# A change to a kernel

A Trainium2 kernel in Tile. Each change is traced through the code before it is run; then its result is given, and at the end why.

## The inputs

From the reference program:

~~~python
D_MODEL = 2048
BATCH = 1
SEQ = 512
DEPTH = 2
SB_HEADS = 8
SB_HEAD_DIM = 128
SB_WIDTH = SB_HEADS * SB_HEAD_DIM
POOL_WINDOWS = (2, 4, 8, 16)
POOL_GROUPS = len(POOL_WINDOWS)
POOL_WIDTH = D_MODEL - SB_WIDTH
POOL_GROUP_DIM = POOL_WIDTH // POOL_GROUPS
MIX_WIDTH = SB_WIDTH + POOL_WIDTH
EVEN_IN = 4 * SB_WIDTH + 2 * POOL_WIDTH
BLOCK_Q = 128
RWKV_HEAD_DIM = 64
RWKV_HEADS = D_MODEL // RWKV_HEAD_DIM
DECAY_LORA = 96
ICLR_LORA = 96
GN_EPS = 64e-5
L2_EPS = 1e-12
LN_EPS = 1e-5
DEEPNORM_ALPHA = (2 * DEPTH) ** 0.25
DEEPNORM_BETA = (8 * DEPTH) ** -0.25
N_EVEN = (DEPTH + 1) // 2
N_ODD = DEPTH // 2
kernel_name = "hybrid_stickbreak_pool_rwkv7"
_drawn_inputs = setup_inputs
def setup_inputs(seed: int = 0) -> dict:
    key = jax.random.key(seed)
    ks = list(jax.random.split(key, 32))
    f32 = jnp.float32
    def nrm(i, shape, scale):
        return scale * jax.random.normal(ks[i], shape, f32)
    def unif(i, shape, lo, hi):
        return jax.random.uniform(ks[i], shape, f32, lo, hi)
    D = D_MODEL
    H, N = RWKV_HEADS, RWKV_HEAD_DIM
    return {
        'x': nrm(0, (BATCH, SEQ, D), 1.0),
        'ev_w_in': nrm(1, (N_EVEN, D, EVEN_IN), D ** -0.5),
        'ev_w_pool': nrm(2, (N_EVEN, POOL_GROUPS, POOL_GROUP_DIM, POOL_GROUP_DIM), POOL_GROUP_DIM ** -0.5),
        'ev_pool_scale': 1.0 + nrm(3, (N_EVEN, POOL_WIDTH), 0.1),
        'ev_w_out': nrm(4, (N_EVEN, MIX_WIDTH, D), DEEPNORM_BETA * MIX_WIDTH ** -0.5),
        'od_mu': unif(5, (N_ODD, 6, D), 0.0, 1.0),
        'od_w_r': nrm(6, (N_ODD, D, D), D ** -0.5),
        'od_w_k': nrm(7, (N_ODD, D, D), D ** -0.5),
        'od_w_v': nrm(8, (N_ODD, D, D), D ** -0.5),
        'od_w_g': nrm(9, (N_ODD, D, D), D ** -0.5),
        'od_w0': unif(10, (N_ODD, D), -6.0, 1.0),
        'od_w1': nrm(11, (N_ODD, D, DECAY_LORA), D ** -0.5),
        'od_w2': nrm(12, (N_ODD, DECAY_LORA, D), 0.5 * DECAY_LORA ** -0.5),
        'od_a0': nrm(13, (N_ODD, D), 0.1),
        'od_a1': nrm(14, (N_ODD, D, ICLR_LORA), D ** -0.5),
        'od_a2': nrm(15, (N_ODD, ICLR_LORA, D), 0.5 * ICLR_LORA ** -0.5),
        'od_k_k': 0.85 + nrm(16, (N_ODD, D), 0.05),
        'od_k_a': 1.0 + nrm(17, (N_ODD, D), 0.05),
        'od_r_k': nrm(18, (N_ODD, H, N), 0.1),
        'od_gn_w': 1.0 + nrm(19, (N_ODD, D), 0.05),
        'od_gn_b': nrm(20, (N_ODD, D), 0.02),
        'od_w_o': nrm(21, (N_ODD, D, D), DEEPNORM_BETA * D ** -0.5),
        'ln_g': 1.0 + nrm(22, (DEPTH, D), 0.02),
        'ln_b': nrm(23, (DEPTH, D), 0.02),
    }
def setup_inputs(seed=0):
    import zlib
    import numpy as np
    out = dict(_drawn_inputs(seed))
    spreads = {}
    factors = {'ev_pool_scale': 4.506,
     'od_w1': 8.0,
     'od_w2': 8.0,
     'od_a0': 8.0,
     'od_k_k': 38.881,
     'od_k_a': 6.398,
     'od_gn_w': 7.106,
     'od_gn_b': 26.939}
    for name, (base, spread) in spreads.items():
        noise = np.random.default_rng([zlib.crc32(name.encode()), seed]).standard_normal(out[name].shape)
        drawn = base * np.exp(spread * noise) if base else spread * noise
        out[name] = __import__('jax').numpy.asarray(drawn.astype(out[name].dtype))
    for name, factor in factors.items():
        out[name] = (out[name] * factor).astype(out[name].dtype)
    return out
~~~

## The kernel

This version passes the check below. Parts that the changes do not touch are left out, as marked.

~~~python
import math
from contextlib import ExitStack
import concourse.bass as bass
import concourse.tile as tile
from concourse import mybir
from concourse.masks import make_identity
F32 = mybir.dt.float32
F32R = mybir.dt.float32r
I32 = mybir.dt.int32
AF = mybir.ActivationFunctionType
ALU = mybir.AluOpType
AX = mybir.AxisListType
PSUM = bass.MemoryType.PSUM
DRAM = bass.MemoryType.DRAM
P = 128
S = 512
D = 2048
NK = D // P
NT = S // P
# ... lines 20 to 24 left out
class Kernel:
    def __init__(self, ctx, tc, ins, out):
        self.ctx, self.tc, self.nc = ctx, tc, tc.nc
        self.i = ins
        self.out = out
    def setup(self):
        nc, tc, ctx = self.nc, self.tc, self.ctx
        self.cst = ctx.enter_context(tc.tile_pool(name="cst", bufs=1))
        self.dram = ctx.enter_context(tc.tile_pool(name="dram", bufs=1, space=DRAM))
        self.lctx = ctx.enter_context(ExitStack())
        self.open_pools()
        c = self.cst
        ident = self.ident = c.tile([P, P], F32, name="ident")
        make_identity(nc, ident)
    def open_pools(self):
# ... lines 40 to 42 left out
        self.psa = self.ps_ctx.enter_context(tc.tile_pool(name="psa", bufs=4, space=PSUM))
        self.wctx = self.ctx.enter_context(ExitStack())
        self.wp = self.wctx.enter_context(tc.tile_pool(name="wp", bufs=3))
    def run(self):
# ... lines 47 to 50 left out
        x1_ctx = self.ctx.enter_context(ExitStack())
        xp = x1_ctx.enter_context(tc.tile_pool(name="x1", bufs=1))
        x1 = [xp.tile([P, S + 1], F32, name=f"x1_{k}") for k in range(NK)]
        for k in range(NK):
            nc.gpsimd.memset(x1[k][:, 0:1], 0.0)
        self.layer0_out(mixed, xhat_d, x1)
        mix_ctx.close()
        self.layer1(x1, x1_ctx)
        self.open_pools()
        self.layer1_out(xhat_d)
    def vectors(self):
        nc, i = self.nc, self.i
        rows = [
            ("psc", i["ev_pool_scale"]), ("mu", i["od_mu"]), ("w0", i["od_w0"]), ("a0", i["od_a0"]),
            ("kk", i["od_k_k"]), ("ka", i["od_k_a"]), ("rk", i["od_r_k"]), ("gw", i["od_gn_w"]),
# ... lines 66 to 68 left out
        for n, ap in rows:
            sh = ap.shape
# ... lines 71 to 76 left out
            flat.append((n, f, f.shape[0]))
        groups, cur, used = [], [], 0
        for n, f, r in flat:
            if used + r > P:
                groups.append((cur, used))
                cur, used = [], 0
            cur.append((n, f, used, r))
            used += r
        groups.append((cur, used))
        self.vec = {}
        with self.tc.tile_pool(name="vecs", bufs=len(groups)) as vp:
            for gi, (g, used) in enumerate(groups):
# ... lines 89 to 91 left out
                pt = self.psa.tile([P, 512], F32, tag="a", name=f"vps{gi}")
                nc.tensor.transpose(pt[:, :used], t[:used, :], self.ident[:used, :used])
                v = self.cst.tile([P, used], F32, name=f"vec{gi}")
                nc.vector.tensor_copy(v, pt[:, :used])
                for n, f, at, r in g:
                    self.vec[n] = v[:, at:at + r]
    def split(self, hi, lo, src):
        self.nc.scalar.copy(hi, src)
        self.nc.vector.tensor_sub(lo, src, hi.bitcast(F32))
    def mm3(self, ps, ah, al, bh, bl, start, stop):
        mm = self.nc.tensor.matmul
        mm(ps, ah, bh, start=start, stop=False)
        mm(ps, ah, bl, start=False, stop=False)
        mm(ps, al, bh, start=False, stop=stop)
    def wunit(self, ap, a, b, pool=None, bufs=None):
        pool = pool or self.wp
        raw = self.wp.tile([P, 1024], F32, tag="wraw", name="wraw", bufs=3)[:, :a * b].rearrange("p (a b) -> p a b", a=a)
        self.nc.sync.dma_start(raw, ap)
        kw = {"bufs": bufs} if bufs else {}
        hi = pool.tile([P, 1024], F32R, tag="whi", name="whi", **kw)[:, :a * b].rearrange("p (a b) -> p a b", a=a)
        lo = pool.tile([P, 1024], F32R, tag="wlo", name="wlo", **kw)[:, :a * b].rearrange("p (a b) -> p a b", a=a)
        self.split(hi, lo, raw)
        return hi, lo
    def gemm_a(self, W, c0, xs, evac, kblocks=NK, pool=None):
        ps = [self.psg.tile([P, S], F32, tag="g", name=f"ga{n}") for n in range(2)]
        for k0 in range(0, kblocks, 4):
            hi, lo = self.wunit(W[k0 * P:(k0 + 4) * P, c0:c0 + 256].rearrange("(k p) n -> p k n", p=P), 4, 256)
            for kk in range(4):
                k = k0 + kk
                for n in range(2):
                    self.mm3(ps[n], hi[:, kk, n * P:(n + 1) * P], lo[:, kk, n * P:(n + 1) * P],
                             xs[k][:, 0, :], xs[k][:, 1, :], k == 0, k == kblocks - 1)
        for n in range(2):
            evac(n, ps[n])
    def rsqrt(self, pool, v, eps, n, name, rows=P):
        nc = self.nc
        x = pool.tile([rows, n], F32, tag="rsx", name=f"rsx{name}")
        nc.vector.tensor_scalar(x, v, eps, None, ALU.add)
        yi = pool.tile([rows, n], I32, tag="rsi", name=f"rsi{name}")
        nc.vector.tensor_scalar(yi, x.bitcast(I32), 1, None, ALU.arith_shift_right)
        nc.vector.tensor_scalar(yi, yi, -1, 0x5F3759DF, ALU.mult, ALU.add)
# ... lines 133 to 139 stand in the diff
            nc.vector.tensor_mul(y, src, t)
            src = y
        return y
    def layer0(self):
        nc, tc, i = self.nc, self.tc, self.i
        x = i["x"][0]
        W = i["ev_w_in"][0]
        xs_ctx = ExitStack()
        xp = xs_ctx.enter_context(tc.tile_pool(name="x0", bufs=1))
        xs = [xp.tile([P, 2, S], F32R, name=f"x0_{k}") for k in range(NK)]
        with tc.tile_pool(name="xload", bufs=2) as lp:
            for c in range(4):
                xc = lp.tile([P, NT, 512], F32, tag="xc", name="xc")
                nc.sync.dma_start(xc, x[:, c * 512:(c + 1) * 512].rearrange("(t p) d -> p t d", p=P))
                for kk in range(4):
                    pt = self.psa.tile([P, S], F32, tag="a", name="xT")
                    for t in range(NT):
                        nc.tensor.transpose(pt[:, t * P:(t + 1) * P], xc[:, t, kk * P:(kk + 1) * P], self.ident)
                    k = c * 4 + kk
                    self.split(xs[k][:, 0, :], xs[k][:, 1, :], pt)
# ... lines 160 to 162 left out
        op = o_ctx.enter_context(tc.tile_pool(name="o0", bufs=1))
        oh = [op.tile([P, S], F32, name=f"oh{h}") for h in range(8)]
        with ExitStack() as actx:
            self.attention(actx, W, xs, oh)
        mp = mixp_ctx.enter_context(tc.tile_pool(name="mix0", bufs=1, side="right"))
        mixed = [mp.tile([P, 2, S], F32R, name=f"mixed{k}") for k in range(NK)]
        with tc.tile_pool(name="ga", bufs=2) as gp:
            for hp in range(4):
                self.gemm_a(W, 3072 + hp * 256, xs,
                            lambda n, ps: self.gate(gp, ps, oh[2 * hp + n], mixed[2 * hp + n]))
        o_ctx.close()
        with ExitStack() as pctx:
            self.pool_and_gates(pctx, W, xs, mixed)
        xs_ctx.close()
        return mixed, mixp_ctx
    def attention(self, ctx, W, xs, oh):
        nc, tc = self.nc, self.tc
        cp = ctx.enter_context(tc.tile_pool(name="attc", bufs=1))
        ap = ctx.enter_context(tc.tile_pool(name="att", bufs=1))
        nc.scalar.preload_act_table_set("natural_log_exp_and_others")
        msk = cp.tile([P, P], F32, name="msk")
        nc.gpsimd.memset(msk, 1.0)
        nc.gpsimd.affine_select(msk, msk, [[1, P]], ALU.is_gt, 0.0, base=0, channel_multiplier=-1)
        tmp = cp.tile([P, P], F32, name="atmp")
        tri = cp.tile([P, P], F32R, name="tri")
        ones = cp.tile([P, P], F32R, name="ones")
        mbig = cp.tile([P, P], F32R, name="mbig")
        idr = cp.tile([P, P], F32R, name="idr")
        tmp2 = cp.tile([P, P], F32, name="atmp2")
# ... lines 192 to 195 left out
        nc.vector.tensor_scalar(mbig, msk, -1.0, -BIG, ALU.add, ALU.mult)
        nc.vector.tensor_copy(idr, self.ident)
        off = [0, 512, 896, 1152]
        width = [512, 384, 256, 128]
        bank = [0, 1, 2, 2]
# ... lines 201 to 203 left out
        TOT = 1280
        qscale = float(128 ** -0.5)
        for hp in range(4):
            q, k, vT = {}, {}, {}
            def ev_q(n, ps):
                t = q[n] = ap.tile([P, 2, S], F32R, tag="q", name="q", bufs=2)
                nc.scalar.activation(t[:, 0, :], ps, AF.Copy, scale=qscale)
                nc.vector.scalar_tensor_tensor(t[:, 1, :], ps, qscale, t[:, 0, :].bitcast(F32), ALU.mult, ALU.subtract)
            def ev_k(n, ps):
                t = k[n] = ap.tile([P, 2, S], F32R, tag="k", name="k", bufs=2)
                self.split(t[:, 0, :], t[:, 1, :], ps)
            def ev_v(n, ps):
                t = vT[n] = ap.tile([P, S], F32, tag="vT", name="vT", bufs=2)
                nc.scalar.copy(t, ps)
            self.gemm_a(W, hp * 256, xs, ev_q)
            self.gemm_a(W, 1024 + hp * 256, xs, ev_k)
            self.gemm_a(W, 2048 + hp * 256, xs, ev_v)
            for n in range(2):
                self.head(ap, q[n], k[n], vT[n], oh[hp * 2 + n], msk, tri, ones, mbig, idr,
                          off, width, bank, bcol, boff, bw, TOT)
    def head(self, ap, q, k, vT, o, msk, tri, ones, mbig, idr, off, width, bank, bcol, boff, bw, TOT):
        nc = self.nc
        mm = nc.tensor.matmul
        vt = self.psa.tile([P, S], F32, tag="a", name="vt")
        for s in range(4):
            nc.tensor.transpose(vt[:, s * P:(s + 1) * P], vT[:, s * P:(s + 1) * P], self.ident)
# ... lines 230 to 243 left out
        nc.scalar.activation(e, e, AF.Exp, scale=-1.0)
        nc.scalar.activation(e, e, AF.Ln, bias=1.0)
# ... lines 246 to 251 left out
        for s in range(3, -1, -1):
            zz = inc[bank[s]][:, bcol[s]:bcol[s] + width[s]]
            for s2 in range(s, 4):
                c0 = (s2 - s) * P
# ... lines 256 to 264 left out
        wh = ap.tile([P, 2, TOT], F32R, tag="sh", name="wh")
        self.split(wh[:, 0, :], wh[:, 1, :], w)
        po = self.psa.tile([P, S], F32, tag="a", name="po")
# ... lines 268 to 271 left out
        nc.scalar.activation(o, po, AF.Copy, scale=0.5)
# ... lines 273 to 275 left out
        nc.scalar.activation(th, ps, AF.Tanh, scale=0.5)
# ... lines 277 to 279 left out
    def pool_and_gates(self, ctx, W, xs, mixed):
# ... lines 281 to 287 left out
        PAD = 16
        for g in range(4):
            win = 2 << g
            pd = {}
            def ev_u(n, ps):
                a = ap.tile([P, PAD + S], F32, tag="pa", name="pa")
                b = ap.tile([P, PAD + S], F32, tag="pb", name="pb")
                cc = ap.tile([P, PAD + S], F32, tag="pc", name="pc")
                nc.gpsimd.memset(a[:, :PAD], 0.0)
                nc.scalar.copy(a[:, PAD:], ps)
                src, dst, sh = a, b, 1
                while sh < win:
                    lo = 2 * sh - 1
                    nc.vector.tensor_add(dst[:, lo:], src[:, lo:], src[:, lo - sh:PAD + S - sh])
                    src, dst = dst, (cc if dst is b else b)
# ... lines 303 to 309 left out
            wh, wl = self.wunit(self.i["ev_w_pool"][0, g].rearrange("(k p) n -> p k n", p=P), 2, 256)
# ... lines 311 to 320 left out
    def proj_ln(self, ctx, W, mixed, residual, after):
        nc, tc = self.nc, self.tc
        sp = ctx.enter_context(tc.tile_pool(name="lns", bufs=1))
        rp = ctx.enter_context(tc.tile_pool(name="wres", bufs=1))
        st = [sp.tile([P, D], F32, name=f"s{t}") for t in range(NT)]
        stats = [sp.tile([P, 8, 6], F32, name=f"st{t}") for t in range(NT)]
        def unit(c0, k0, nk, w, pool=None, bufs=None):
# ... lines 328 to 337 left out
        for c0, wd in ((0, 512), (512, 512), (1024, 512), (1536, 256)):
            nk = 1024 // wd
            ps = [self.psg.tile([P, 512], F32, tag="g", name=f"gb{t}")[:, :wd] for t in range(NT)]
            for k0 in range(0, NK, nk):
# ... lines 342 to 346 left out
                else:
                    for t in range(NT):
                        for kk in range(nk):
                            mms(ps[t], t, k0 + kk, w, kk)
                        evac(t, c0, wd, ps[t])
        ws = [unit(1792, k0, 4, 256, rp, NK // 4) for k0 in range(0, NK, 4)]
        for t in range(NT):
            ps = self.psg.tile([P, 512], F32, tag="g", name="gb")[:, :256]
            for k in range(NK):
# ... lines 356 to 360 left out
            after(t, st[t], mv[:, 0:1], rstd)
    def mm3b(self, ps, ah, al, bh, bl, start, stop):
        mm = self.nc.tensor.matmul
        mm(ps, ah, bh, start=start, stop=False)
        mm(ps, al, bh, start=False, stop=False)
        mm(ps, ah, bl, start=False, stop=stop)
    def layer0_out(self, mixed, xhat_d, x1):
        nc, tc = self.nc, self.tc
        x = self.i["x"][0]
        with ExitStack() as ctx:
            xr = ctx.enter_context(tc.tile_pool(name="xres", bufs=2))
            hp = ctx.enter_context(tc.tile_pool(name="xhat", bufs=1))
            xh = {}
            def residual(t, c0, w):
                r = xr.tile([P, 512], F32, tag="xr", name="xr")[:, :w]
                nc.sync.dma_start(r, x[t * P:(t + 1) * P, c0:c0 + w])
                return r
            def after(t, sf, mean, rstd):
                nc.vector.tensor_scalar(sf, sf, mean, rstd, ALU.subtract, ALU.mult)
                nc.sync.dma_start(xhat_d[t * P:(t + 1) * P, :], sf)
                xh[t] = sf
                for c in range(4):
                    pt = self.psa.tile([P, 512], F32, tag="a", name="x1ps")
                    for kk in range(4):
                        k = c * 4 + kk
                        nc.tensor.transpose(pt[:, kk * P:(kk + 1) * P], sf[:, k * P:(k + 1) * P], self.ident)
                    for kk in range(4):
                        k = c * 4 + kk
                        dst = x1[k][:, 1 + t * P:1 + (t + 1) * P]
                        g, b = self.vec["lg"][:, k:k + 1], self.vec["lb"][:, k:k + 1]
                        if kk % 2:
                            nc.scalar.activation(dst, pt[:, kk * P:(kk + 1) * P], AF.Identity, scale=g, bias=b)
                        else:
                            nc.vector.tensor_scalar(dst, pt[:, kk * P:(kk + 1) * P], g, b, ALU.mult, ALU.add)
            self.proj_ln(ctx, self.i["ev_w_out"][0], mixed, residual, after)
    def consts1(self, cp, tp, xp):
        nc = self.nc
        f = lambda n, w=P: tp.tile([P, w], F32, name="c1" + n)
        mk = self.mk = cp.tile([P, P], F32, name="mk")
        nc.gpsimd.memset(mk, 1.0)
        nc.gpsimd.affine_select(mk[:64, :64], mk[:64, :64], [[1, 64]], ALU.is_gt, 0.0, base=0, channel_multiplier=-1)
        nc.gpsimd.affine_select(mk[:64, 64:], mk[:64, 64:], [[1, 64]], ALU.is_ge, 0.0, base=0, channel_multiplier=-1)
        nc.vector.tensor_copy(mk[64:, :], mk[:64, :])
# ... lines 404 to 410 left out
        self.md = cp.tile([P, 64], F32, name="md")
        self.m1 = cp.tile([P, 64], F32, name="m1")
        self.m2 = cp.tile([P, 64], F32, name="m2")
        nc.vector.tensor_copy(self.md, t16)
        nc.vector.tensor_sub(self.m1, t32, t16)
        nc.vector.tensor_scalar(self.m2, t32, -1.0, 1.0, ALU.mult, ALU.add)
        self.hm = cp.tile([P, 2], F32, name="hm")
# ... lines 418 to 423 left out
        self.qm = cp.tile([P, 2], F32, name="qm")
# ... lines 425 to 427 left out
        bo = f("bo")
        nc.gpsimd.memset(bo, 0.0)
        nc.gpsimd.memset(bo[:64, :64], 1.0)
        nc.gpsimd.memset(bo[64:, 64:], 1.0)
        self.bo = cp.tile([P, P], F32R, name="bor")
        nc.vector.tensor_copy(self.bo, bo)
        sel = f("sel", 512)
        nc.gpsimd.memset(sel, 0.0)
        for half in range(2):
            v = sel[64 * half:64 * half + 64].rearrange("p (a b) -> p a b", b=32)
            nc.gpsimd.affine_select(v, v, [[-2, 16], [1, 32]], ALU.not_equal, 1.0, base=-half, channel_multiplier=0)
        self.sel = xp.tile([P, 16, 32], F32R, name="selr")
        nc.vector.tensor_copy(self.sel.rearrange("p a b -> p (a b)"), sel)
# ... lines 441 to 459 stand in the diff
        return out
    def layer1(self, x1, x1_ctx):
        nc, tc, i = self.nc, self.tc, self.i
        dr = self.dram
        r_d = dr.tile([16, P, S], F32, name="r_d")
# ... lines 465 to 490 stand in the diff
            spill(k_d, n, p, ps)
            sq = tp.tile([P, S], F32, tag="sp", name="sq", bufs=2)
            nc.scalar.activation(sq, ps, AF.Square, scale=self.vec["kk"][:, p:p + 1])
            sr = tp.tile([P, 2, S], F32R, tag="sqr", name="sqr", bufs=1)
            self.split(sr[:, 0, :], sr[:, 1, :], sq)
            for j in range(2):
                nc.tensor.matmul(ss[:32, :], self.sel[:, p, :], sr[:, j, :], start=p == 0 and j == 0, stop=p == 15 and j == 1)
        for c in range(8):
            self.gemm_a(i["od_w_k"][0], c * 256, m, lambda n, ps: ev_k(c, n, ps))
        sm = tp.tile([32, S], F32, tag="sp", name="ssm", bufs=2)
        nc.vector.tensor_scalar(sm, ss[:32, :], 1e-30, None, ALU.max)
        rn = self.rsqrt(tp, sm, 0.0, S, "kk", rows=32)
        nc.vector.tensor_scalar(rn, rn, 1.0 / L2_EPS, None, ALU.min)
# ... lines 504 to 510 stand in the diff
                for kk in range(8):
                    k = k0 + kk
                    self.mm3(ps, wh[:, kk, :], wl[:, kk, :], m[k][:, 0, :], m[k][:, 1, :], k == 0, k == NK - 1)
            h = hid[nm] = hp.tile([96, 2, S], F32R, name="hid" + nm)
            if nm == "w":
                t = tp.tile([96, S], F32, tag="sp", name="th", bufs=2)
                nc.scalar.activation(t, ps, AF.Tanh)
# ... lines 518 to 524 stand in the diff
            nc.vector.scalar_tensor_tensor(th, th, 1.0, ps, ALU.add, ALU.mult)
# ... lines 526 to 549 stand in the diff
        nc.gpsimd.memset(uc.rearrange("p a b -> p (a b)")[:, ::17], 1.0)
        nd2 = tp.tile([P, 16, 32], F32, name="nd2")
        nc.gpsimd.memset(nd2, 0.0)
        sets = {}
        def vproj(p):
            ps = pv.tile([P, S], F32, tag="v", name="vps")
# ... lines 556 to 662 stand in the diff
            n1 = tp.tile([P, 8, 64], F32, tag="i1", name="n1")
            nc.gpsimd.tensor_mul(n1, N, bc(self.m1))
            n2 = tp.tile([P, 8, 64], F32, tag="i2", name="n2")
            nc.gpsimd.tensor_mul(n2, N, bc(self.m2))
            out = nd2[:, :, :16].rearrange("p t (b c) -> p c b t", b=2)
            v = nd.rearrange("p c (h b t) -> p h c b t", h=2, b=2)
            nc.vector.tensor_add(out, v[:, 0], v[:, 1])
            lt = tp.tile([P, 16, 32], F32, tag="i3", name="lt")
            nc.vector.transpose(lt.rearrange("p a b -> p (a b)"), nd2.rearrange("p a b -> p (a b)"))
            la = tp.tile([P, 16, 16], F32, tag="i4", name="la")
            nc.vector.tensor_add(la, lt[:, :, :16], lt[:, :, 16:])
            pr = tp.tile([P, 16, 16], F32, tag="i5", name="pr")
            for t in range(1, 16):
                q = pr[:, :t, :t]
                nc.vector.tensor_mul(q, uc[:, :t, :t], la[:, t, :t].unsqueeze(1).to_broadcast([P, t, t]))
                nc.vector.tensor_reduce(uc[:, :t, t], q, AX.X, ALU.add)
            dd = tp.tile([P, 2, 8, 64], F32, tag="dd", name="dd")
            for j in range(2):
                e = tp.tile([P, 16, 2, 16], F32, tag="i3", name="e")
                src = uc.rearrange("p s t -> p t s") if j == 0 else uc
                for h in range(2):
                    nc.scalar.activation(e[:, :, h, :], src, AF.Copy, scale=self.hm[:, h:h + 1])
                tb = tp.tile([P, 16, 32], F32, tag="i0", name="tb")
                nc.vector.transpose(tb.rearrange("p a b -> p (a b)"), e.rearrange("p a h b -> p (a h b)"))
                d = dd[:, j]
                for h in range(2):
                    nc.scalar.activation(d[:, :, 32 * h:32 * h + 32].rearrange("p c (b t) -> p c b t", b=2),
                                         tb[:, :, :16].rearrange("p t (b c) -> p c b t", b=2),
                                         AF.Copy, scale=self.qm[:, h:h + 1])
            D, DT = dd[:, 0], dd[:, 1]
            def prod(name, L, R):
                g = aux(name).rearrange("p (c n) -> p c n", c=8)
                for c in range(8):
                    for rows in (slice(0, 64), slice(64, 128)):
                        mm(g[rows, c, :], L[rows, c, :], R[rows, c, :], start=True, stop=True)
                return g
            q1 = tp.tile([P, 8, 64], F32, tag="i5", name="q1")
            nc.scalar.copy(q1, prod("q1", n1, DT))
            u3 = tp.tile([P, 8, 64], F32, tag="i1", name="u3")
            u3t = tp.tile([P, 8, 64], F32, tag="i3", name="u3t")
            nc.vector.tensor_add(u3t, DT, prod("c1t", D, q1))
            nc.vector.tensor_add(u3, D, prod("c1", q1, D))
# ... lines 705 to 746 stand in the diff
            nc.vector.tensor_reduce(sm, O, AX.X, ALU.add)
            nc.vector.tensor_scalar(sm, sm, 1.0 / 64, None, ALU.mult)
            nc.vector.tensor_sub(O, O, bc(sm))
            sq = tp.tile([P, 8, 64], F32, tag="pt", name="gsq")
            nc.scalar.activation(sq, O, AF.Square)
            nc.vector.tensor_reduce(sm, sq, AX.X, ALU.add)
            nc.vector.tensor_scalar(sm, sm, 1.0 / 64, None, ALU.mult)
            rs = self.rsqrt(tp, sm, GN_EPS, 8, "gn")
            nc.vector.tensor_mul(O, O, bc(rs))
            g = aux("ot")
            for t in range(4):
                nc.tensor.transpose(g[:, t * P:(t + 1) * P], s["O"][:, t].rearrange("p h n -> p (h n)"), self.ident)
# ... lines 759 to 775 stand in the diff
        nc, tc, i = self.nc, self.tc, self.i
        with ExitStack() as ctx:
            mp = ctx.enter_context(tc.tile_pool(name="mix1", bufs=1))
            cp = ctx.enter_context(tc.tile_pool(name="lnc", bufs=1))
            rp = ctx.enter_context(tc.tile_pool(name="res1", bufs=2))
            mixed = [mp.tile([P, 2, S], F32R, name=f"mixd{k}") for k in range(NK)]
            for k in range(NK):
                t = rp.tile([P, S], F32, tag="ml", name="ml")
                nc.sync.dma_start(t, self.m_d[k])
                self.split(mixed[k][:, 0, :], mixed[k][:, 1, :], t)
            bv = {}
            for n, ap in (("g0", i["ln_g"][0:1]), ("b0", i["ln_b"][0:1]), ("g1", i["ln_g"][1:2]), ("b1", i["ln_b"][1:2])):
                t = bv[n] = cp.tile([P, D], F32, name="ln" + n)
                nc.sync.dma_start(t, ap.to_broadcast([P, D]))
            def residual(t, c0, w):
                r = rp.tile([P, 512], F32, tag="xr", name="xr")[:, :w]
                nc.sync.dma_start(r, xhat_d[t * P:(t + 1) * P, c0:c0 + w])
                nc.gpsimd.tensor_mul(r, r, bv["g0"][:, c0:c0 + w])
                nc.gpsimd.tensor_add(r, r, bv["b0"][:, c0:c0 + w])
                return r
            def after(t, sf, mean, rstd):
                for c in range(4):
                    sl = slice(c * 512, c * 512 + 512)
                    nc.vector.scalar_tensor_tensor(sf[:, sl], sf[:, sl], mean, bv["g1"][:, sl], ALU.subtract, ALU.mult)
                    nc.vector.scalar_tensor_tensor(sf[:, sl], sf[:, sl], rstd, bv["b1"][:, sl], ALU.mult, ALU.add)
                    nc.sync.dma_start(self.out[0, t * P:(t + 1) * P, sl], sf[:, sl])
            self.proj_ln(ctx, i["od_w_o"][0], mixed, residual, after)
def build(tc, ins, out):
    with ExitStack() as ctx:
        k = Kernel(ctx, tc, ins, out)
        k.run()
_INS = ["x", "ev_w_in", "ev_w_pool", "ev_pool_scale", "ev_w_out", "od_mu", "od_w_r", "od_w_k", "od_w_v", "od_w_g",
        "od_w0", "od_w1", "od_w2", "od_a0", "od_a1", "od_a2", "od_k_k", "od_k_a", "od_r_k", "od_gn_w", "od_gn_b",
        "od_w_o", "ln_g", "ln_b"]
def kernel(**inputs):
# ... lines 811 to 815 left out
    for name in _INS:
        a = np.ascontiguousarray(inputs[name])
        arrays[f"in_{name}"] = a
        aps[name] = nc.dram_tensor(f"in_{name}", a.shape, mybir.dt.from_np(a.dtype), kind="ExternalInput").ap()
# ... lines 820 to 824 left out
~~~

## The check

Each version is built for the chip and then run in the instruction-level simulator with its race detector on. The run must end, and the outputs must be finite and agree with the reference within bounds. A version can fail by a data race, a semaphore race, a deadlock, NaN or inf, wrong values, a read of memory that it has not written, or a refusal by the build. The simulator fills memory that was never written with NaN and refuses most reads of bytes that still belong to an earlier tile. Tile gives a tile its slot at its first write; tiles of one tag take their slots in the order in which the code first writes them, while other ready work may be reordered; a deadlock over slots is found when the kernel is built.

## Change 1, to the kernel above

~~~diff
--- before.py
+++ after.py
@@ -133,7 +133,7 @@
         y = pool.tile([rows, n], F32, tag="rsy", name=f"rsy{name}")
         t = pool.tile([rows, n], F32, tag="rst", name=f"rst{name}")
         src = yi.bitcast(F32)
-        for _ in range(4):
+        for _ in range(3):
             nc.vector.tensor_mul(t, src, src)
             nc.vector.tensor_mul(t, t, x)
             nc.vector.tensor_scalar(t, t, -0.5, 1.5, ALU.mult, ALU.add)
@@ -441,19 +441,23 @@
         self.rst = cp.tile([P, 8, 64], F32, name="rst")
         nc.gpsimd.memset(self.rst, 1.0)
         nc.gpsimd.memset(self.rst[:, :, 0:1], 0.0)
+        self.omu = cp.tile([P, 96], F32, name="omu")
+        nc.vector.tensor_scalar(self.omu, self.vec["mu"], -1.0, 1.0, ALU.mult, ALU.add)
+        self.pcs = cp.tile([P, 16, 8], F32, name="pcs")
         self.hv = {}
         for n in ("w0", "a0", "kk", "ka"):
             t = self.hv[n] = cp.tile([P, 16], F32, name="h" + n)
             nc.vector.tensor_scalar(t, self.vec[n], 0.5, None, ALU.mult)
         t = self.hv["oka"] = cp.tile([P, 16], F32, name="oka")
         nc.vector.tensor_scalar(t, self.vec["ka"], -0.5, 1.0, ALU.mult, ALU.add)
-    def mixes(self, mp, tp, x1, xx, j):
+    def mixes(self, mp, tp, x1, j):
         nc = self.nc
         out = []
         for k in range(NK):
             t = tp.tile([P, S], F32, tag="mxf", name="mxf", bufs=2)
-            mu = self.vec["mu"][:, j * 16 + k:j * 16 + k + 1]
-            nc.vector.scalar_tensor_tensor(t, xx[k], mu, x1[k][:, 1:], ALU.mult, ALU.add)
+            c = slice(j * 16 + k, j * 16 + k + 1)
+            nc.scalar.activation(t, x1[k][:, 1:], AF.Copy, scale=self.omu[:, c])
+            nc.vector.scalar_tensor_tensor(t, x1[k][:, :S], self.vec["mu"][:, c], t, ALU.mult, ALU.add)
             m = mp.tile([P, 2, S], F32R, tag="mx", name="mx")
             self.split(m[:, 0, :], m[:, 1, :], t)
             out.append(m)
@@ -465,26 +469,26 @@
         k_d = dr.tile([16, P, S], F32, name="k_d")
         g_d = dr.tile([16, P, S], F32, name="g_d")
         rn_d = dr.tile([32, S], F32, name="rn_d")
+        ar_d = dr.tile([16, P, 1024], F32, name="ar_d")
+        bk_d = dr.tile([16, P, 1024], F32, name="bk_d")
+        bc_d = dr.tile([16, P, S], F32, name="bc_d")
         m_d = self.m_d = dr.tile([16, P, S], F32, name="m_d")
         cp = self.lctx.enter_context(tc.tile_pool(name="cst1", bufs=1, side="right"))
         mp = self.lctx.enter_context(tc.tile_pool(name="mx", bufs=16, side="right"))
-        hp = self.lctx.enter_context(tc.tile_pool(name="lora", bufs=1, side="right"))
+        hp = x1_ctx.enter_context(tc.tile_pool(name="lora", bufs=1))
         xp = x1_ctx.enter_context(tc.tile_pool(name="xx", bufs=1))
         with tc.tile_pool(name="c1tmp", bufs=1) as tp:
             self.consts1(cp, tp, xp)
-        xx = [xp.tile([P, S], F32, name=f"xx{k}") for k in range(NK)]
-        for k in range(NK):
-            nc.vector.tensor_sub(xx[k], x1[k][:, 0:S], x1[k][:, 1:S + 1])
         tp = x1_ctx.enter_context(tc.tile_pool(name="l1t", bufs=1))
         def spill(dst, n, c, ps):
             t = tp.tile([P, S], F32, tag="sp", name="spill", bufs=2)
             nc.scalar.copy(t, ps)
             nc.sync.dma_start(dst[c], t)
             return t
-        m = self.mixes(mp, tp, x1, xx, 0)
+        m = self.mixes(mp, tp, x1, 0)
         for c in range(8):
             self.gemm_a(i["od_w_r"][0], c * 256, m, lambda n, ps: spill(r_d, n, 2 * c + n, ps))
-        m = self.mixes(mp, tp, x1, xx, 2)
+        m = self.mixes(mp, tp, x1, 2)
         ss = self.psa.tile([P, S], F32, tag="a", name="ssq")
         def ev_k(c, n, ps):
             p = 2 * c + n
@@ -504,7 +508,7 @@
         nc.sync.dma_start(rn_d[:, :], rn)
         hid = {}
         for nm, j, w in (("w", 1, i["od_w1"][0]), ("a", 4, i["od_a1"][0])):
-            m = self.mixes(mp, tp, x1, xx, j)
+            m = self.mixes(mp, tp, x1, j)
             ps = self.psg.tile([P, S], F32, tag="g", name="lo")[:96, :]
             for k0 in (0, 8):
                 wh, wl = self.wunit(w[k0 * P:(k0 + 8) * P, :].rearrange("(k p) n -> p k n", p=P), 8, 96)
@@ -518,7 +522,7 @@
                 self.split(h[:, 0, :], h[:, 1, :], t)
             else:
                 self.split(h[:, 0, :], h[:, 1, :], ps)
-        m = self.mixes(mp, tp, x1, xx, 5)
+        m = self.mixes(mp, tp, x1, 5)
         def ev_g(c, n, ps):
             th = tp.tile([P, S], F32, tag="sp", name="gth", bufs=2)
             nc.scalar.activation(th, ps, AF.Tanh, scale=0.5)
@@ -526,24 +530,80 @@
             nc.sync.dma_start(g_d[2 * c + n], th)
         for c in range(8):
             self.gemm_a(i["od_w_g"][0], c * 256, m, lambda n, ps: ev_g(c, n, ps))
-        m = self.mixes(mp, tp, x1, xx, 3)
+            for p in (2 * c, 2 * c + 1):
+                self.prep(tp, p, hid, r_d, k_d, rn_d, ar_d, bk_d, bc_d)
+        m = self.mixes(mp, tp, x1, 3)
         x1_ctx.close()
         self.ps_ctx.close()
         self.wctx.close()
         with ExitStack() as sctx:
-            self.scan(sctx, m, hid, r_d, k_d, g_d, rn_d, m_d)
+            self.scan(sctx, m, ar_d, bk_d, bc_d, g_d, m_d)
         self.lctx.close()
-    def scan(self, ctx, xv, hid, r_d, k_d, g_d, rn_d, m_d):
+    def prep(self, tp, p, hid, r_d, k_d, rn_d, ar_d, bk_d, bc_d):
+        nc, i = self.nc, self.i
+        CE = math.exp(-0.5) / 2
+        T = lambda tag, name, shape=(P, S): tp.tile(list(shape), F32, tag=tag, name=name)
+        c8 = lambda t: t.rearrange("p (c t) -> p c t", c=8)
+        col = lambda v: v[:, p:p + 1]
+        r, k, rn = T("pr", "pr"), T("pk", "pk"), T("pn", "pn")
+        nc.sync.dma_start(r, r_d[p])
+        nc.sync.dma_start(k, k_d[p])
+        for h in range(2):
+            nc.sync.dma_start(rn[64 * h:64 * h + 64, :], rn_d[2 * p + h:2 * p + h + 1, :].to_broadcast([64, S]))
+        w2 = T("w2", "w2", (96, 2, P))
+        nc.sync.dma_start(w2[:, 0, :], i["od_w2"][0][:, p * P:(p + 1) * P])
+        nc.sync.dma_start(w2[:, 1, :], i["od_a2"][0][:, p * P:(p + 1) * P])
+        w2h = tp.tile([96, 2, 2, P], F32R, tag="w2h", name="w2h")
+        self.split(w2h[:, 0], w2h[:, 1], w2)
+        pre = []
+        for j, nm in enumerate("wa"):
+            ps = self.psa.tile([P, S], F32, tag="a", name="pre" + nm)
+            self.mm3(ps, w2h[:, 0, j, :], w2h[:, 1, j, :], hid[nm][:, 0, :], hid[nm][:, 1, :], True, True)
+            pre.append(ps)
+        tw, ta = T("ptw", "ptw"), T("pta", "pta")
+        nc.scalar.activation(tw, pre[0], AF.Tanh, bias=col(self.hv["w0"]), scale=0.5)
+        nc.scalar.activation(ta, pre[1], AF.Tanh, bias=col(self.hv["a0"]), scale=0.5)
+        nc.scalar.activation(tw, tw, AF.Copy, bias=1.0)
+        L = T("pL", "pL")
+        nc.vector.tensor_tensor_scan(L, self.rst.rearrange("p a b -> p (a b)"), tw, 0.0, ALU.mult, ALU.add)
+        Pi = T("pPi", "pPi", (P, 8, 65))
+        nc.gpsimd.memset(Pi[:, :, 0:1], 1.0)
+        nc.scalar.activation(Pi[:, :, 1:], c8(L), AF.Exp, scale=-CE)
+        iP = tw
+        nc.scalar.activation(iP, L, AF.Exp, scale=CE)
+        nc.gpsimd.tensor_copy(self.pcs[:, p, :].unsqueeze(2), Pi[:, :, 64:65])
+        AR, BK = T("pAR", "pAR", (P, 8, 2, 64)), T("pBK", "pBK", (P, 8, 2, 64))
+        nc.vector.scalar_tensor_tensor(rn, k, col(self.hv["kk"]), rn, ALU.mult, ALU.mult)
+        nc.vector.scalar_tensor_tensor(AR[:, :, 0, :], c8(rn), -2.0, Pi[:, :, 0:64], ALU.mult, ALU.mult)
+        nc.vector.tensor_mul(AR[:, :, 1, :], c8(r), Pi[:, :, 1:])
+        nc.sync.dma_start(ar_d[p], AR.rearrange("p a b c -> p (a b c)"))
+        nc.vector.scalar_tensor_tensor(rn, ta, 1.0, rn, ALU.add, ALU.mult)
+        nc.vector.tensor_mul(BK[:, :, 0, :], c8(rn), c8(iP))
+        nc.scalar.activation(ta, ta, AF.Identity, scale=col(self.hv["ka"]), bias=col(self.hv["oka"]))
+        nc.vector.tensor_mul(k, k, ta)
+        nc.vector.tensor_mul(BK[:, :, 1, :], c8(k), c8(iP))
+        nc.sync.dma_start(bk_d[p], BK.rearrange("p a b c -> p (a b c)"))
+        nc.vector.scalar_tensor_tensor(r, r, col(self.vec["rk"]), k, ALU.mult, ALU.mult)
+        rk = tp.tile([P, 2, S], F32R, tag="sqr", name="rkr")
+        self.split(rk[:, 0, :], rk[:, 1, :], r)
+        pb = self.psa.tile([P, S], F32, tag="a", name="pb")
+        for j in range(2):
+            nc.tensor.matmul(pb, self.bo, rk[:, j, :], start=j == 0, stop=j == 1)
+        bc = T("pL", "pbc")
+        nc.scalar.copy(bc, pb)
+        nc.sync.dma_start(bc_d[p], bc)
+    def scan(self, ctx, xv, ar_d, bk_d, bc_d, g_d, m_d):
         nc, tc, i = self.nc, self.tc, self.i
         mm = nc.tensor.matmul
-        CE = math.exp(-0.5) / 2
         pv = ctx.enter_context(tc.tile_pool(name="pv", bufs=2, space=PSUM))
-        pa = ctx.enter_context(tc.tile_pool(name="pa", bufs=3, space=PSUM))
+        pa = ctx.enter_context(tc.tile_pool(name="pa", bufs=2, space=PSUM))
+        po = ctx.enter_context(tc.tile_pool(name="po", bufs=1, space=PSUM))
         pc = ctx.enter_context(tc.tile_pool(name="pc", bufs=3, space=PSUM))
         wp = ctx.enter_context(tc.tile_pool(name="swp", bufs=2))
-        st = ctx.enter_context(tc.tile_pool(name="set", bufs=2))
+        st = ctx.enter_context(tc.tile_pool(name="set", bufs=3))
         tp = ctx.enter_context(tc.tile_pool(name="stmp", bufs=1))
         Wv = i["od_w_v"][0]
+        lo, hi = slice(0, 64), slice(64, 128)
         aux = lambda n: pa.tile([P, S], F32, tag="a", name=n)
         uc = tp.tile([P, 16, 16], F32, name="uc")
         nc.gpsimd.memset(uc, 0.0)
@@ -556,107 +616,55 @@
             for k0 in (0, 8):
                 raw = wp.tile([P, 8, P], F32, tag="wraw", name="wraw")
                 nc.sync.dma_start(raw, Wv[k0 * P:(k0 + 8) * P, p * P:(p + 1) * P].rearrange("(k p) n -> p k n", p=P))
-                hi = wp.tile([P, 8, P], F32R, tag="whi", name="whi")
-                lo = wp.tile([P, 8, P], F32R, tag="wlo", name="wlo")
-                self.split(hi, lo, raw)
+                wh = wp.tile([P, 8, P], F32R, tag="whi", name="whi")
+                wl = wp.tile([P, 8, P], F32R, tag="wlo", name="wlo")
+                self.split(wh, wl, raw)
                 for kk in range(8):
                     k = k0 + kk
-                    self.mm3(ps, hi[:, kk, :], lo[:, kk, :], xv[k][:, 0, :], xv[k][:, 1, :], k == 0, k == NK - 1)
-            vT = st.tile([P, S], F32, tag="vT", name="vT")
+                    self.mm3(ps, wh[:, kk, :], wl[:, kk, :], xv[k][:, 0, :], xv[k][:, 1, :], k == 0, k == NK - 1)
+            vT = tp.tile([P, S], F32, tag="vT", name="vT", bufs=2)
             nc.scalar.copy(vT, ps)
             sets.setdefault(p, {})["vT"] = vT
-        def prep(p):
+        def gprod(p):
             s = sets.setdefault(p, {})
-            ld = {}
-            for n, src in (("r", r_d[p]), ("k", k_d[p]), ("g", g_d[p])):
-                t = ld[n] = tp.tile([P, S], F32, tag="ld" + n, name="ld" + n)
-                nc.sync.dma_start(t, src)
-            rn = tp.tile([P, S], F32, tag="ldn", name="ldn")
-            for h in range(2):
-                nc.sync.dma_start(rn[64 * h:64 * h + 64, :], rn_d[2 * p + h:2 * p + h + 1, :].to_broadcast([64, S]))
-            r, k = ld["r"], ld["k"]
-            s["g"] = ld["g"]
-            w2 = tp.tile([96, 2, P], F32, tag="w2", name="w2")
-            nc.sync.dma_start(w2[:, 0, :], i["od_w2"][0][:, p * P:(p + 1) * P])
-            nc.sync.dma_start(w2[:, 1, :], i["od_a2"][0][:, p * P:(p + 1) * P])
-            w2h = tp.tile([96, 2, 2, P], F32R, tag="w2h", name="w2h")
-            self.split(w2h[:, 0], w2h[:, 1], w2)
-            pw, pq = aux("pw"), aux("pq")
-            for j, (nm, ps) in enumerate((("w", pw), ("a", pq))):
-                self.mm3(ps, w2h[:, 0, j, :], w2h[:, 1, j, :], hid[nm][:, 0, :], hid[nm][:, 1, :], True, True)
-            col = lambda v: v[:, p:p + 1]
-            tw = tp.tile([P, S], F32, tag="i2", name="tw")
-            nc.scalar.activation(tw, pw, AF.Tanh, bias=col(self.hv["w0"]), scale=0.5)
-            ta = tp.tile([P, S], F32, tag="i1", name="ta")
-            nc.scalar.activation(ta, pq, AF.Tanh, bias=col(self.hv["a0"]), scale=0.5)
-            nc.vector.tensor_scalar(tw, tw, 1.0, None, ALU.add)
-            L = tp.tile([P, S], F32, tag="i0", name="L")
-            nc.vector.tensor_tensor_scan(L, self.rst.rearrange("p a b -> p (a b)"), tw, 0.0, ALU.mult, ALU.add)
-            Pi = s["Pi"] = st.tile([P, 8, 65], F32, tag="Pi", name="Pi")
-            nc.gpsimd.memset(Pi[:, :, 0:1], 1.0)
-            c8 = lambda t: t.rearrange("p (c t) -> p c t", c=8)
-            nc.scalar.activation(Pi[:, :, 1:], c8(L), AF.Exp, scale=-CE)
-            iP = tw
-            nc.scalar.activation(iP, L, AF.Exp, scale=CE)
-            LE = s["LE"] = st.tile([P, 8, 2, 64], F32, tag="LE", name="LE")
-            LO = s["LO"] = st.tile([P, 8, 2, 64], F32, tag="LO", name="LO")
-            BK = tp.tile([P, 8, 2, 64], F32, tag="BK", name="BK")
-            nc.vector.scalar_tensor_tensor(rn, k, col(self.hv["kk"]), rn, ALU.mult, ALU.mult)
-            nc.vector.scalar_tensor_tensor(LE[:, :, 0, :], c8(rn), -2.0, Pi[:, :, 0:64], ALU.mult, ALU.mult)
-            nc.vector.tensor_mul(LE[:, :, 1, :], c8(r), Pi[:, :, 1:])
-            nc.sync.dma_start(LO[64:], LE[64:])
-            nc.vector.scalar_tensor_tensor(rn, ta, 1.0, rn, ALU.add, ALU.mult)
-            nc.vector.tensor_mul(BK[:, :, 0, :], c8(rn), c8(iP))
-            nc.scalar.activation(ta, ta, AF.Identity, scale=col(self.hv["ka"]), bias=col(self.hv["oka"]))
-            nc.vector.tensor_mul(k, k, ta)
-            nc.vector.tensor_mul(BK[:, :, 1, :], c8(k), c8(iP))
-            nc.vector.scalar_tensor_tensor(r, r, col(self.vec["rk"]), k, ALU.mult, ALU.mult)
-            rk = tp.tile([P, 2, S], F32R, tag="dd", name="rkr")
-            self.split(rk[:, 0, :], rk[:, 1, :], r)
-            pb = aux("pb")
-            for j in range(2):
-                mm(pb, self.bo, rk[:, j, :], start=j == 0, stop=j == 1)
-            bv = s["bv"] = st.tile([P, S], F32, tag="bv", name="bv")
-            nc.vector.tensor_mul(bv, s["vT"], pb)
-            N = tp.tile([P, 8, 64], F32, tag="N", name="N")
-            AB = s["AB"] = st.tile([64, 8, 2, 64], F32, tag="AB", name="AB")
-            mk4 = lambda rows, c0, c1: self.mk[rows, c0:c1].unsqueeze(1).to_broadcast([64, 4, c1 - c0])
-            lo, hi = slice(0, 64), slice(64, 128)
-            for odd in (1, 0):
-                rows = hi if odd else lo
+            AR = s["AR"] = st.tile([P, 8, 2, 64], F32, tag="AR", name="AR")
+            nc.sync.dma_start(AR.rearrange("p a b c -> p (a b c)"), ar_d[p])
+            BK = tp.tile([P, 8, P], F32, tag="BK", name="BK", bufs=2)
+            nc.sync.dma_start(BK.rearrange("p a b -> p (a b)"), bk_d[p])
+            N = s["N"] = tp.tile([P, 8, 64], F32, tag="N", name="N", bufs=2)
+            s["Z"] = []
+            for h, rows in ((0, lo), (1, hi)):
+                Z = st.tile([P, 8, P], F32, tag=f"Z{h}", name=f"Z{h}")
                 for b in range(2):
-                    g = aux("g")
-                    g4 = g.rearrange("p (c n) -> p c n", c=4)
+                    g = aux("g").rearrange("p (c n) -> p c n", c=4)
                     for c in range(4):
-                        cc = 4 * b + c
-                        mm(g4[:, c, :], BK[rows, cc].rearrange("p a b -> p (a b)"),
-                           LE[rows, cc].rearrange("p a b -> p (a b)"), start=True, stop=True)
-                    cs = slice(4 * b, 4 * b + 4)
-                    nc.vector.tensor_mul(N[rows, cs, :], g4[lo, :, :64], mk4(lo, 0, 64))
-                    nc.vector.tensor_mul(AB[:, cs, odd, :], g4[lo, :, 64:], mk4(lo, 64, 128))
-                    dst = LO[lo, cs] if odd else LE[hi, cs]
-                    nc.vector.tensor_mul(dst.rearrange("p c a b -> p c (a b)"), g4[hi], mk4(hi, 0, 128))
+                        mm(g[:, c, :], BK[rows, 4 * b + c, :], AR[rows, 4 * b + c].rearrange("p a b -> p (a b)"),
+                           start=True, stop=True)
+                    nc.vector.tensor_mul(Z[:, 4 * b:4 * b + 4, :], g, self.mk.unsqueeze(1).to_broadcast([P, 4, P]))
+                nc.scalar.copy(N[rows], Z[lo, :, :64])
+                s["Z"].append(Z)
             BT = s["BT"] = st.tile([P, 8, P], F32, tag="BT", name="BT")
             for b in range(2):
                 g = aux("bt")
                 for c in range(4):
-                    nc.tensor.transpose(g[:, c * P:(c + 1) * P], BK[:, 4 * b + c].rearrange("p a b -> p (a b)"), self.ident)
+                    nc.tensor.transpose(g[:, c * P:(c + 1) * P], BK[:, 4 * b + c, :], self.ident)
                 nc.scalar.copy(BT[:, 4 * b:4 * b + 4, :], g.rearrange("p (c n) -> p c n", c=4))
-            s["U"] = inverse(N)
-            RX = s["RX"] = st.tile([P, 8, 2, 64], F32, tag="RX", name="RX")
+        def vprep(p):
+            s = sets[p]
+            bv = s["bv"] = tp.tile([P, S], F32, tag="bv", name="bv", bufs=2)
+            nc.sync.dma_start(bv, bc_d[p])
+            nc.vector.tensor_mul(bv, s["vT"], bv)
             RS = s["RS"] = st.tile([P, 8, 2, 64], F32, tag="RS", name="RS")
-            nc.gpsimd.memset(RX[lo, 0, 0, :], 0.0)
-            nc.gpsimd.memset(RX[hi, 0, 1, :], 0.0)
+            nc.gpsimd.memset(RS[lo], 0.0)
             g = aux("vt")
             for t in range(4):
                 nc.tensor.transpose(g[:, t * P:(t + 1) * P], s["vT"][:, t * P:(t + 1) * P], self.ident)
             g5 = g.rearrange("p (t h n) -> p t h n", t=4, h=2)
             for par, rows in ((0, lo), (1, hi)):
-                nc.scalar.copy(RX[hi, par::2, 0, :], g5[rows, :, 0, :])
-                nc.scalar.copy(RX[lo, par::2, 1, :], g5[rows, :, 1, :])
                 nc.scalar.copy(RS[hi, par::2], g5[rows])
-        def inverse(N):
-            U = st.tile([P, 8, 64], F32, tag="U", name="U")
+        def inverse(p):
+            N = sets[p]["N"]
+            U = sets[p]["U"] = st.tile([P, 8, 64], F32, tag="U", name="U")
             bc = lambda m: m.unsqueeze(1).to_broadcast([P, 8, 64])
             nd = tp.tile([P, 8, 64], F32, tag="i0", name="nd")
             nc.gpsimd.tensor_mul(nd, N, bc(self.md))
@@ -705,42 +713,52 @@
             q2 = tp.tile([P, 8, 64], F32, tag="i5", name="q2")
             nc.scalar.copy(q2, prod("q2", n2, u3t))
             nc.vector.tensor_add(U, u3, prod("c2", q2, u3))
-            return U
         def chain(p):
             s = sets[p]
-            lo, hi = slice(0, 64), slice(64, 128)
-            LE, LO, RX, RS, U, AB, BT, Pi = (s[n] for n in ("LE", "LO", "RX", "RS", "U", "AB", "BT", "Pi"))
+            AR, RS, U, BT, Z = (s[n] for n in ("AR", "RS", "U", "BT", "Z"))
+            half = (lo, hi)
             O = s["O"] = tp.tile([P, 4, 2, 64], F32, tag="O", name="O")
+            M = None
+            o = po.tile([P, 8, 64], F32, tag="o", name="o")
             for c in range(8):
+                pC = self.pcs[:, p, c:c + 1]
                 xa = pc.tile([P, S], F32, tag="c", name="xa")
-                mm(xa[lo, :64], LE[:, c, 0, :], RX[:, c, 0, :], start=True, stop=True)
-                mm(xa[hi, :64], LO[:, c, 0, :], RX[:, c, 1, :], start=True, stop=True)
+                for h in range(2):
+                    mm(xa[half[h], :64], Z[h][:, c, :64], RS[:, c, h, :], start=True, stop=c == 0)
+                    if c:
+                        mm(xa[half[h], :64], AR[half[h], c, 0, :], M[half[h], :], start=False, stop=True)
                 xs = tp.tile([P, 64], F32, tag="xs", name="xs", bufs=2)
                 nc.vector.tensor_copy(xs, xa[:, :64])
                 sa = pc.tile([P, S], F32, tag="c", name="sa")
-                mm(sa[lo, :64], U[lo, c, :], xs[lo, :], start=True, stop=True)
-                mm(sa[hi, :64], U[hi, c, :], xs[hi, :], start=True, stop=True)
+                for h in range(2):
+                    mm(sa[half[h], :64], U[half[h], c, :], xs[half[h], :], start=True, stop=True)
                 nc.vector.tensor_copy(RS[lo, c, 0, :], sa[lo, :64])
                 nc.scalar.copy(RS[lo, c, 1, :], sa[hi, :64])
+                Mn = None
                 if c < 7:
-                    m0 = tp.tile([P, 64], F32, tag="m0", name="m0", bufs=2)
-                    nc.gpsimd.tensor_scalar(m0[lo], RX[lo, c, 0, :], Pi[lo, c, 64:65], None, ALU.mult)
-                    nc.gpsimd.tensor_scalar(m0[hi], RX[hi, c, 1, :], Pi[hi, c, 64:65], None, ALU.mult)
                     s1 = pc.tile([P, S], F32, tag="c", name="s1")
-                    mm(s1[lo, :64], BT[:, c, 0:64], RS[:, c, 0, :], start=True, stop=True)
-                    mm(s1[hi, :64], BT[:, c, 64:128], RS[:, c, 1, :], start=True, stop=True)
-                    nc.vector.scalar_tensor_tensor(RX[lo, c + 1, 0, :], s1[lo, :64], Pi[lo, c, 64:65], m0[lo], ALU.mult, ALU.add)
-                    nc.vector.scalar_tensor_tensor(RX[hi, c + 1, 1, :], s1[hi, :64], Pi[hi, c, 64:65], m0[hi], ALU.mult, ALU.add)
-                if c % 2 == 0:
-                    o = pv.tile([P, S], F32, tag="o", name="o", bufs=1) if False else pc.tile([P, S], F32, tag="c", name="o")
-                rows = hi if c % 2 else lo
-                for h, X in ((0, LE), (1, LO)):
-                    mm(o[rows, 64 * h:64 * h + 64], X[:, c, 1, :], RX[:, c, h, :], start=True, stop=False)
-                    mm(o[rows, 64 * h:64 * h + 64], AB[:, c, h, :], RS[lo, c, h, :], start=False, stop=True)
-                if c % 2:
-                    nc.scalar.copy(O[:, c // 2], o[:, :128].rearrange("p (h n) -> p h n", h=2))
+                    for h in range(2):
+                        mm(s1[half[h], :64], BT[:, c, 64 * h:64 * h + 64], RS[:, c, h, :], start=True, stop=True)
+                    Mn = tp.tile([P, 64], F32, tag="M", name="M", bufs=3)
+                    if c:
+                        m0 = tp.tile([P, 64], F32, tag="m0", name="m0", bufs=2)
+                        nc.gpsimd.tensor_scalar(m0, M, pC, None, ALU.mult)
+                        nc.vector.scalar_tensor_tensor(Mn, s1[:, :64], pC, m0, ALU.mult, ALU.add)
+                    else:
+                        nc.vector.tensor_scalar(Mn, s1[:, :64], pC, None, ALU.mult)
+                for h in range(2):
+                    oo = o[half[h], c, :]
+                    if c:
+                        mm(oo, AR[half[h], c, 1, :], M[half[h], :], start=True, stop=False)
+                    mm(oo, Z[h][:, c, 64:], RS[:, c, h, :], start=c == 0, stop=True)
+                M = Mn
+            for h in range(2):
+                for par in range(2):
+                    nc.scalar.copy(O[half[par], :, h, :], o[half[h], par::2, :])
         def post(p):
             s = sets[p]
+            gt = tp.tile([P, S], F32, tag="ldg", name="ldg")
+            nc.sync.dma_start(gt, g_d[p])
             O = s["O"].rearrange("p t h n -> p (t h) n")
             sm = tp.tile([P, 8], F32, tag="gs", name="gs")
             bc = lambda t: t.unsqueeze(2).to_broadcast([P, 8, 64])
@@ -759,17 +777,22 @@
             m = tp.tile([P, S], F32, tag="pt", name="gm")
             nc.scalar.activation(m, g, AF.Identity, scale=self.vec["gw"][:, p:p + 1], bias=self.vec["gb"][:, p:p + 1])
             nc.vector.tensor_add(m, m, s["bv"])
-            nc.vector.scalar_tensor_tensor(m, m, 0.5, s["g"], ALU.mult, ALU.mult)
+            nc.vector.scalar_tensor_tensor(m, m, 0.5, gt, ALU.mult, ALU.mult)
             nc.sync.dma_start(m_d[p], m)
             del sets[p]
+        gprod(0)
+        inverse(0)
         vproj(0)
-        prep(0)
+        vprep(0)
+        gprod(1)
         vproj(1)
         for p in range(16):
             chain(p)
             if p < 15:
-                prep(p + 1)
+                inverse(p + 1)
+                vprep(p + 1)
             if p < 14:
+                gprod(p + 2)
                 vproj(p + 2)
             post(p)
     def layer1_out(self, xhat_d):
~~~

### Trace

1. Hunks in order.
- `rsqrt`: Newton trips 4 to 3.
- `consts1`/`mixes`: new `omu` [128,96] and `pcs` [128,16,8]; the mix uses `omu` and `mu`, with no `xx`.
- `layer1` head: DRAM `ar_d`, `bk_d`, `bc_d`; `lora` moves to `x1_ctx`; `xx` removed.
- Call sites of `mixes`.
- New method `prep` inside the gate loop: `l1t` tags, `psa` tag `a`.
- `scan` pools: `pa` 3 to 2, new `po` 1, `set` 2 to 3.
- `gprod`, `vprep`: `AR`, `BK`, `N`, `Z0`/`Z1`, `BT`, `bv`, `RS`.
- `inverse(p)` reads `sets[p]`.
- `chain`: `xa`, `s1`, `o`, `M` rewritten.
- `post` loads `gt`; new call order.

2. `rsqrt`. The seed error of about 3.4e-2 goes to about 1.8e-3, 5e-6 and 3e-11, which is below fp32 rounding. Three trips suffice.

3. `mixes`. The old value was (prev − cur)·mu + cur. The new value is cur·(1−mu) + prev·mu, with `x1[k][:, :S]` as prev. These are equal. `omu` has 6·16 = 96 columns and is written in `consts1` before the first `mixes`. Copy with a pointer scale already occurs in `inverse` (`scale=self.hm[:, h:h + 1]`), and the Trainium skill, "ScalarE: Activation LUTs", allows scale as an immediate or a per-partition pointer.

4. `prep`.
- It reads `r_d`, `k_d`, `rn_d` and `hid`, all written earlier in `layer1`. `hp` lives in `x1_ctx`, which closes after the last `prep`.
- `activation(tw, tw, AF.Copy, bias=1.0)` computes tw + 1 with an immediate bias. On the special operand handling of Copy the Trainium skill does not say, so this stays a small open point for the build.
- `bc` takes tag `pL` after both Exp reads of `L`.
- `rkr` takes tag `sqr`, the same shape as `sr`, with one slot either way.
- `psa` has 4 slots. `ssq` is released after `sm`, and `prew`, `prea` and `pb` need 3.
- `pcs[:, p, :]` is written for p = 0..15 before `scan`. The GpSimd copy is SBUF to SBUF.

5. Space.
- In `layer1`, `xx` frees 16·2048 = 32768 bytes. `prep` adds `pr`, `pk`, `pn`, `ptw`, `pta`, `pL` (12288), `pPi` 2080, `pAR`+`pBK` 8192, `w2` 1024 and `w2h` 2048, about 25.6 KB. The peak falls.
- In `scan`, `mx` holds 64 KiB.
- `set` holds 3·(AR 4 + Z0 4 + Z1 4 + BT 4 + RS 4 + U 2) = 66 KiB.
- `swp` holds 2·12 = 24 KiB.
- `stmp` holds vT 4, BK 8, N 4, bv 4, i0–i5 about 11, dd 4, O 2, pt 2, ldg 2, uc and nd2 3, and small tiles about 2, about 46 KiB.
- The total is about 200 KiB plus `cst` and `cst1` (about 6 KiB), near the usable figure of about 208 KiB. Some lines are left out, so an exact byte total cannot be formed, and a refusal for space stays possible.
- PSUM uses 2+2+1+3 = 8 banks, exactly the 8 available.

6. Slots.
- `AR`, `Z`, `BT` (3): `gprod(p+2)` writes while set p is done and set p+1 is live.
- `N` (2): `N(p+2)` takes the slot of `N(p)`, whose `inverse` has run.
- `vT` (2): `vT(p+2)` follows `vprep(p)`.
- `bv` (2): `bv(p+1)` is written before `post(p)`, so two are live. `bv(p+2)` waits on `post(p)`, which needs only `aux("ot")`, earlier in tag order than the aux tiles of `inverse(p+2)`.
- With `pa` at 2, the evacuating reads of each aux tile need no later aux tile.
- `o` and `O` at 1: `o(p+1)` waits on the copies into `O(p)`, and `O(p+1)` waits on `post(p)`. Neither depends on chain p+1.
No cycle appears.

7. Values in `gprod`. `g` has rows (b tokens; k tokens) and columns (a tokens, r tokens), masked by `mk` [strict | inclusive]. `Z[lo, :, :64]` is the old `N`. `Z[hi]` is the old `LE[hi]`/`LO[lo]`, and `Z[lo, :, 64:]` is the old `AB`. Each `g` receives one row tile only, because `rows` is fixed per `h`.

8. `xa` arithmetic. `Z[h][:, c, :64]` is contracted over 128 rows against `RS[:, c, h, :]`. `RS[lo]` is zero from `memset(RS[lo], 0.0)` until `sa` is copied in, later in the same trip, so the ab block contributes nothing and ak·V remains. For c = 0 the state is zero and the second matmul is skipped. For c = 1..7 `AR[half[h], c, 0, :]` against `M[half[h], :]` adds a·state. `Mn` = s1·pC + M·pC matches the old `RX` update, and `M` with 3 slots covers `M` and `Mn`.

9. Written-bits. In `xa`, h = 0 writes partitions 0–63 and h = 1 writes 64–127, which are different quadrants. The Trainium skill, "PSUM — Partial Sum Buffer", states that a start clears bits, not data, over the bank for the written quadrants. In `o`, each start for chunk c therefore clears only the bits of finished chunks, and their data survives to the final copies. At c = 0 the `Z` matmul carries the start. The sums are right.

10. Do the new accumulation pairs share a PE tile? The same page warns that two TensorE writes from different row tiles must not reach one bank at the same time. It gives the measured case as row tiles of one tiling mode writing one bank and quadrant.
- Trip c = 1, h = 1, `xa`: `mm(xa[hi, :64], Z[1][:, 1, :64], RS[:, 1, 1, :], start=True)` uses rows 0–127 at row position 0.
- `mm(xa[hi, :64], AR[hi, 1, 0, :], M[hi, :], start=False)` uses rows 64–127 at row position 64, in the same bank and quadrants 2–3.
- The second matmul occupies array rows that the first also occupies. The two are not disjoint tiles of one tiling mode, so the measured case does not describe this pair.
- The disjoint 64-row pair is `AR[lo]` and `AR[hi]`, which write quadrants 0–1 and 2–3 respectively. `sa` and `prod` have that shape too.
- `o` repeats the pattern: `AR[hi, c, 1, :]` (row 64, 64 rows), then `Z[1][:, c, 64:]` (row 0, 128 rows) into `o[hi, c, :]`.
- In the old code both accumulating matmuls started at row 0 (`X[:, c, 1, :]`, `AB[:, c, h, :]`). A pair starting at rows 64 and 0 into one bank and quadrant is new, and Tile orders such TensorE writes by queue only.
- Whether an overlapping 128-row tile counts as a different row tile, the Trainium skill does not say. This is the open risk, and overlap of the array rows argues against concurrency.

11. Final copies. `O[half[par], :, h, :]` receives `o[half[h], par::2, :]`. Chunk c lands in `O[half[c % 2], c // 2, h]`, the old layout, and all of `O` is written. All four copies run on ScalarE after the last matmul, and Tile orders them against TensorE by bank. `gt` is loaded from `g_d[p]`, written in `ev_g`.

12. Weighing. No fault is certain on the printed lines, and the arithmetic matches the old form term by term. The possible faults rank as follows: a space refusal in `scan` (step 5), met first at the build; then a bank conflict from the mixed-row accumulation in `xa` and `o` (step 10); then the Copy bias. The riskiest new access is `mm(xa[half[h], :64], AR[half[h], c, 0, :], M[half[h], :], start=False, stop=True)`. Its partner `Z[h][:, c, :64]` spans all 128 rows, which keeps the pair from being disjoint row tiles. The forecast is a pass, with real doubt.

Verdict before the run: it passes the check (chance of passing: 52 in 100).

### Result

The version passed the check.

## Why change 1 passed

A near version failed with a data race:

~~~text
PsumBankConflict: PSUM bank conflict (core 0): PE WRITE(o_11272) and the earlier PE WRITE(o_11272) both use PSUM bank 6, partitions 0-31, and nothing orders them: the earlier instruction is PE instruction #6787 and engine PE is only synchronized with PE instructions through #6783. PSUM collision: two Tensor Engine matmuls from different row tiles (stationary operands at SBUF partitions 0 and 64, tiling mode 64x64) write the same PSUM bank quadrant (partitions 0-63 and 0-63) without ordering. The PE array runs different row tiles of one tiling mode concurrently; on trn2 this is NRT error 1004 (PSUM_COLLISION) at 4 or more fp32 columns per matmul and silently wrong sums at 1-2 columns.
[cut]
~~~

From that version to this one:

~~~diff
--- before.py
+++ after.py
@@ -597,5 +597,6 @@
         mm = nc.tensor.matmul
         pv = ctx.enter_context(tc.tile_pool(name="pv", bufs=2, space=PSUM))
-        pa = ctx.enter_context(tc.tile_pool(name="pa", bufs=3, space=PSUM))
+        pa = ctx.enter_context(tc.tile_pool(name="pa", bufs=2, space=PSUM))
+        po = ctx.enter_context(tc.tile_pool(name="po", bufs=1, space=PSUM))
         pc = ctx.enter_context(tc.tile_pool(name="pc", bufs=3, space=PSUM))
         wp = ctx.enter_context(tc.tile_pool(name="swp", bufs=2))
@@ -719,4 +720,5 @@
             O = s["O"] = tp.tile([P, 4, 2, 64], F32, tag="O", name="O")
             M = None
+            o = po.tile([P, 8, 64], F32, tag="o", name="o")
             for c in range(8):
                 pC = self.pcs[:, p, c:c + 1]
@@ -745,14 +747,13 @@
                     else:
                         nc.vector.tensor_scalar(Mn, s1[:, :64], pC, None, ALU.mult)
-                if c % 2 == 0:
-                    o = pc.tile([P, S], F32, tag="c", name="o")
                 for h in range(2):
-                    oo = o[half[c % 2], 64 * h:64 * h + 64]
+                    oo = o[half[h], c, :]
                     if c:
                         mm(oo, AR[half[h], c, 1, :], M[half[h], :], start=True, stop=False)
                     mm(oo, Z[h][:, c, 64:], RS[:, c, h, :], start=c == 0, stop=True)
-                if c % 2:
-                    nc.scalar.copy(O[:, c // 2], o[:, :128].rearrange("p (h n) -> p h n", h=2))
                 M = Mn
+            for h in range(2):
+                for par in range(2):
+                    nc.scalar.copy(O[half[par], :, h, :], o[half[h], par::2, :])
         def post(p):
             s = sets[p]
~~~

The weakest place was the PSUM output of `chain`. In the near version `oo = o[half[c % 2], 64 * h:64 * h + 64]` put both heads on the same partitions of one bank. For c ≥ 1, `AR[half[h], c, 1, :]` is a 64-row stationary operand starting at partition 0 for h = 0 and at 64 for h = 1. That matches the message: `o_11272`, stationary operands at partitions 0 and 64, tiling mode 64x64, outputs on partitions 0-63 and 0-63. These are the only 64-row stationary operands that write `o` (`Z[h][:, c, 64:]` spans 128 rows), and partitions 0-63 mean an even c of 2 or more. The rule comes from the message and the Trainium skill, "PSUM — Partial Sum Buffer": different row tiles of one tiling mode must not write one bank and quadrant unordered. Here `oo = o[half[h], c, :]` ties the output half to the row tile, so rows 0-63 write partitions 0-63 and rows 64-127 write 64-127. Eight chunks of 64 fp32 fill one 2 KiB bank, taken from the new pool `po`; `pa` drops to 2, so 2+2+1+3 = 8 banks. The earlier kernel also wrote `o[rows, ...]`, protected because `X[:, c, 1, :]` and `AB[:, c, h, :]` both start at partition 0. On a chip: not run.

The trace in hindsight. Step 10 decided it: it named the 64-row pair `AR[lo]`, `AR[hi]` and placed their outputs on quadrants 0–1 and 2–3. Step 5 holds in "i0–i5 about 11": the tags `i0`, `i1`, `i2`, `i3`, `i5` hold 2 KiB each and `i4` 1 KiB, which is 11, and the listed parts of `stmp` sum to 4+8+4+4+11+4+2+2+2+3+2 = 46, so the figure stands; the sum itself rested in part on left-out lines, and "about 6 KiB" was a guess. The result settles the space doubt and the Copy bias for the build. It settles the 128-row with 64-row accumulation of step 10 for the simulator only; on a chip, not run.

To carry over. When a 128-row matmul is split into 64-row matmuls whose stationary operands start at partitions 0 and 64, list the bank and output partitions of each; two such row tiles writing the same quadrant of one bank collide unless something orders them.
